# A change to a kernel

A Trainium2 kernel in Tile. Each change is traced through the code before it is run; then its result is given, and at the end why.

## The inputs

From the reference program:

~~~python
D_MODEL = 2048
BATCH = 1
SEQ = 256
DEPTH = 1
MEM_LEN = 256
HEAD_DIM = 128
CONV_WIDTH = D_MODEL // 2
ATTN_WIDTH = D_MODEL - CONV_WIDTH
N_ATTN_HEADS = ATTN_WIDTH // HEAD_DIM
CONV_KERNEL = 31
MOBA_BLOCK = 256
MOBA_TOPK = 3
MOBA_Q_CHUNK = 16
N_XATTN_HEADS = 4
XATTN_HEAD_DIM = 128
XATTN_WIDTH = N_XATTN_HEADS * XATTN_HEAD_DIM
D_FF = 5632
ROPE_THETA = 10000.0
RMS_EPS = 1e-6
LN_EPS = 1e-5
FFN_RES_SCALE = 0.5
IN_PROJ_WIDTH = 2 * CONV_WIDTH + 3 * ATTN_WIDTH
NEG_INF = -1e30
kernel_name = 'hybrid_conformer_moba_macaron_layer'
_drawn_inputs = setup_inputs
def setup_inputs(seed: int = 0) -> dict:
    key = jax.random.key(seed)
    ks = jax.random.split(key, 26)
    L = DEPTH
    def w(k, shape, fan_in):
        return jax.random.normal(k, shape, jnp.float32) * (fan_in ** -0.5)
    def gain(k, n):
        return 1.0 + 0.05 * jax.random.normal(k, (L, n), jnp.float32)
    def small(k, shape):
        return 0.02 * jax.random.normal(k, shape, jnp.float32)
    return {
        'x': jax.random.normal(ks[0], (BATCH, SEQ, D_MODEL), jnp.float32),
        'mem': jax.random.normal(ks[1], (BATCH, MEM_LEN, D_MODEL), jnp.float32),
        'ffn1_pre_g': gain(ks[2], D_MODEL),
        'ffn1_w_gu': w(ks[3], (L, D_MODEL, 2 * D_FF), D_MODEL),
        'ffn1_w_down': w(ks[4], (L, D_FF, D_MODEL), D_FF),
        'ffn1_post_g': gain(ks[5], D_MODEL),
        'mix_pre_g': gain(ks[6], D_MODEL),
        'w_in': w(ks[7], (L, D_MODEL, IN_PROJ_WIDTH), D_MODEL),
        'conv_w_dw': w(ks[8], (L, CONV_KERNEL, CONV_WIDTH), CONV_KERNEL),
        'conv_b_dw': small(ks[9], (L, CONV_WIDTH)),
        'conv_ln_g': gain(ks[10], CONV_WIDTH),
        'conv_ln_b': small(ks[11], (L, CONV_WIDTH)),
        'w_out': w(ks[12], (L, CONV_WIDTH + ATTN_WIDTH, D_MODEL), CONV_WIDTH + ATTN_WIDTH),
        'mix_post_g': gain(ks[13], D_MODEL),
        'xattn_pre_g': gain(ks[14], D_MODEL),
        'mem_g': gain(ks[15], D_MODEL),
        'xattn_w_q': w(ks[16], (L, D_MODEL, XATTN_WIDTH), D_MODEL),
        'xattn_w_kv': w(ks[17], (L, D_MODEL, 2 * XATTN_WIDTH), D_MODEL),
        'xattn_w_o': w(ks[18], (L, XATTN_WIDTH, D_MODEL), XATTN_WIDTH),
        'xattn_post_g': gain(ks[19], D_MODEL),
        'ffn2_pre_g': gain(ks[20], D_MODEL),
        'ffn2_w_gu': w(ks[21], (L, D_MODEL, 2 * D_FF), D_MODEL),
        'ffn2_w_down': w(ks[22], (L, D_FF, D_MODEL), D_FF),
        'ffn2_post_g': gain(ks[23], D_MODEL),
    }
def setup_inputs(seed=0):
    import zlib
    import numpy as np
    out = dict(_drawn_inputs(seed))
    spreads = {}
    factors = {'conv_ln_b': 4.165, 'ffn2_pre_g': 2.994, 'ffn2_post_g': 4.301}
    for name, (base, spread) in spreads.items():
        noise = np.random.default_rng([zlib.crc32(name.encode()), seed]).standard_normal(out[name].shape)
        drawn = base * np.exp(spread * noise) if base else spread * noise
        out[name] = __import__('jax').numpy.asarray(drawn.astype(out[name].dtype))
    for name, factor in factors.items():
        out[name] = (out[name] * factor).astype(out[name].dtype)
    return out
~~~

## The kernel

This version passes the check below. Parts that the changes do not touch are left out, as marked.

~~~python
from collections import deque
from contextlib import ExitStack
import concourse.bass as bass
import concourse.tile as tile
from concourse import mybir
from concourse._compat import with_exitstack
F32 = mybir.dt.float32
F32R = mybir.dt.float32r
AF = mybir.ActivationFunctionType
ALU = mybir.AluOpType
AX = mybir.AxisListType
P = 128
S = 256
D = 2048
KT = D // P
DFF = 5632
NG = DFF // 512
KF = DFF // P
TAPS = 31
HEADS = 8
XH = 4
RMS_EPS = 1e-6
LN_EPS = 1e-5
SCALE = 128.0 ** -0.5
RAW, HI, LO, TMP = 4, 4, 3, 2
STEP_DVE, STEP_ACT, STEP_POOL = 1.2, 1.3, 2.4
TAIL = 3
KV_AT1 = [36, 37, 38, 39]
KV_AT2 = [6, 7, 8, 9]
M_COS, M_SIN, M_MASK, M_W = 0, 256, 512, 896
M_PROD = M_W + 8 * TAPS
S_G1, S_GM, S_GX, S_GMEM, S_G2 = 0, 16, 32, 48, 64
S_CW, S_CB, S_LG, S_LB = 80, 80 + 8 * TAPS, 88 + 8 * TAPS, 96 + 8 * TAPS
S_W = 104 + 8 * TAPS
class Background:
    def __init__(self):
        self.main = deque()
        self.dve = deque()
        self.pool = deque()
        self.credit = [0.0, 0.0, 0.0]
    def add(self, fn, dve=0.0, act=0.0, pool=0.0):
        self.main.append((fn, dve, act, pool))
    def cut(self):
        self.main.append(None)
    def urgent(self, pieces):
        for fn, dve, act in reversed(pieces):
            self.main.appendleft(None)
            self.main.appendleft((fn, dve, act, 0.0))
    def spend(self, dve, act, pool):
        for n, c in enumerate((dve, act, pool)):
            self.credit[n] -= c
    def step(self):
        self.credit = [min(c + d, d) for c, d in zip(self.credit, (STEP_DVE, STEP_ACT, STEP_POOL))]
        while self.main:
            p = self.main.popleft()
            if p is None:
                break
            p[0]()
            self.spend(*p[1:])
        while self.dve and self.credit[0] > 0:
            self.dve.popleft()()
            self.spend(0.4, 0.0, 0.0)
        while self.pool and self.credit[1] > 0 and self.credit[2] > 0:
            self.pool.popleft()()
            self.spend(0.0, 0.4, 0.7)
    def flush(self):
        while self.main:
            p = self.main.popleft()
            if p is not None:
                p[0]()
    def flush_taps(self):
        while self.dve or self.pool:
            for q in (self.dve, self.pool):
                if q:
                    q.popleft()()
class Weights:
    def __init__(self, nc, pool, chunk, sm):
        self.nc, self.pool, self.chunk, self.sm = nc, pool, chunk, sm
        self.entries = []
        self.raw, self.hi, self.lo = {}, {}, {}
        self.n_raw = self.n_hi = self.n_lo = self.pos = 0
        self.marks = []
        self.limit = None
    def add(self, src, gains=None, key=None):
        self.entries.append((src, gains, key))
    def load(self, upto):
        while self.n_raw < min(upto + 1, len(self.entries)):
            t = self.pool.tile([P, 1024], F32, name="raw", bufs=RAW)
            src = self.entries[self.n_raw][0]
            for c in (slice(0, 512), slice(512, 1024)) if self.n_raw == 0 else (slice(0, 1024),):
                self.nc.sync.dma_start(t[:, c], src[:, c])
            self.raw[self.n_raw] = t
            self.n_raw += 1
    def parts(self, i):
        gains = self.entries[i][1]
        if gains is None:
            return [(slice(0, 1024), None)]
        n = 1024 // len(gains)
        return [(slice(e * n, (e + 1) * n), self.sm[:, g:g + 1]) for e, g in enumerate(gains)]
    def split_hi(self, upto):
        while self.n_hi < min(upto + 1, len(self.entries)):
            i = self.n_hi
            self.load(i)
            key = self.entries[i][2]
            if key is not None:
                c = self.chunk().rearrange("p a b c -> p (a b c)")
                self.hi[key] = c[:, 0:1024]
                self.lo[key] = c[:, 1024:2048]
            else:
                key = i
                self.hi[key] = self.pool.tile([P, 1024], F32R, name="hi", bufs=HI)
            for c, g in self.parts(i):
                if g is None:
                    self.nc.scalar.activation(self.hi[key][:, c], self.raw[i][:, c], AF.Copy)
                else:
                    self.nc.scalar.activation(self.hi[key][:, c], self.raw[i][:, c], AF.Copy, scale=g)
            self.n_hi += 1
    def split_lo(self, upto):
        while self.n_lo < min(upto + 1, len(self.entries)):
            i = self.n_lo
            self.split_hi(i)
            key = self.entries[i][2]
            if key is None:
                key = i
                self.lo[key] = self.pool.tile([P, 1024], F32R, name="lo", bufs=LO)
            raw = self.raw.pop(i)
            for c, g in self.parts(i):
                h = self.hi[key][:, c].bitcast(F32)
                if g is None:
                    self.nc.vector.tensor_tensor(self.lo[key][:, c], raw[:, c], h, ALU.subtract)
                else:
                    self.nc.vector.scalar_tensor_tensor(self.lo[key][:, c], raw[:, c], g, h,
                                                        ALU.mult, ALU.subtract)
            self.n_lo += 1
    def ahead(self, hi=None, lo=None):
        i = self.pos
        hi = HI - 1 if hi is None else hi
        lo = LO - 1 if lo is None else lo
        top = len(self.entries) if self.limit is None else self.limit
        self.split_hi(min(i + hi, top + HI - TAIL))
        self.split_lo(min(i + lo, top))
        self.load(self.n_lo - 1 + RAW)
    def mark(self):
        self.marks.append(len(self.entries) - 1)
    def take(self):
        while self.entries[self.pos][2] is not None:
            self.pos += 1
        i = self.pos
        self.split_lo(i)
        self.pos += 1
        return self.hi.pop(i), self.lo.pop(i)
    def held(self, key):
        return self.hi.pop(key), self.lo.pop(key)
@with_exitstack
def layer_kernel(ctx: ExitStack, tc: tile.TileContext, x, mem, eye, consts, smalls, post_g,
                 f1_gu, f1_down, w_in, w_out, x_q, x_k, x_v, x_o, f2_gu, f2_down, out):
    nc = tc.nc
    cp = ctx.enter_context(tc.tile_pool(name="cp", bufs=1))
    wp = ctx.enter_context(tc.tile_pool(name="wp", bufs=3))
    ap = ctx.enter_context(tc.tile_pool(name="ap", bufs=1))
    pp = ctx.enter_context(tc.tile_pool(name="pp", bufs=8, space=bass.MemoryType.PSUM))
    ctx.enter_context(tc.manual_schedule())
    bg = Background()
    def bank():
        return pp.tile([P, 512], F32, name="ps")
    def tmp():
        return ap.tile([P, 512], F32, name="tmp", bufs=TMP)
    def chunk(dt=F32R):
        if dt == F32R:
            return ap.tile([P, 4, 2, 256], F32R, tag="chunk", bufs=15, name="ck")
        return ap.tile([P, 2048], F32, tag="chunk", bufs=15, name="cf")
    def scal(n=1):
        return ap.tile([P, n], F32, name=f"scal{n}", bufs=10)
    def two(v):
        return v.rearrange("p (a b) -> p a b", a=2)
    def bc2(rb):
        return rb[:, None, :].to_broadcast([P, 2, 256])
    h = cp.tile([P, 2, D], F32, name="h")
    ident = cp.tile([P, P], F32, name="ident")
    nc.scalar.dma_start(ident, eye)
    sm = cp.tile([P, S_W], F32, name="sm")
    nc.scalar.dma_start(sm[:, 0:S_CW], smalls[:, 0:S_CW])
    warm = cp.tile([P, 1], F32, name="warm")
    nc.vector.memset(warm, 1.0)
    nc.scalar.activation(warm, warm, AF.Silu)
    ones = cp.tile([P, P], F32, name="ones")
    nc.vector.memset(ones, 1.0)
    eps = cp.tile([P, 2], F32, name="eps")
    nc.vector.memset(eps[:, 0:1], RMS_EPS)
    nc.vector.memset(eps[:, 1:2], LN_EPS)
    W = Weights(nc, wp, chunk, sm)
    def add_ffn(gu, down, gain, extra):
        for g in range(NG):
            for k in range(KT):
                W.add(gu[g, k], [gain + k] * (2 if len(W.entries) == 0 else 1))
        for hf in range(2):
            for k in range(KF):
                W.add(down[hf, k])
                extra(hf, k)
        W.mark()
    def kv_extra(half, hf, k, at):
        if hf == 1 and k in at:
            u = at.index(k)
            W.add(x_k[half, u], [S_GMEM + 4 * u + e for e in range(4)], ("k", half, u))
    add_ffn(f1_gu, f1_down, S_G1, lambda hf, k: kv_extra(0, hf, k, KV_AT1))
    for n in range(32):
        u = 2 * (n % 8)
        W.add(w_in[n // 16, n % 16], [S_GM + u, S_GM + u + 1])
    for g in (3, 2, 4):
        for k in range(KT):
            W.add(w_in[g, k], [S_GM + k])
    for hf in range(2):
        for k in range(KT):
            W.add(w_out[hf, k])
            kv_extra(1, hf, k, KV_AT2)
    W.mark()
    for u in range(8):
        W.add(x_q[u], [S_GX + 2 * u, S_GX + 2 * u + 1])
    for u in range(8):
        W.add(x_v[u // 4, u % 4], [S_GMEM + 4 * (u % 4) + e for e in range(4)])
        if u >= 2:
            W.add(x_o[(u - 2) // 4, (u - 2) % 4], None, ("o", u - 2))
    for u in (6, 7):
        W.add(x_o[u // 4, u % 4], None, ("o", u))
    add_ffn(f2_gu, f2_down, S_G2, lambda hf, k: None)
    def step(mm, k):
        W.ahead()
        hi, lo = W.take()
        mm(k, hi, lo)
        bg.step()
    def rsqrt_of(ssq, n, eps_col, scale):
        s1 = ssq
        if n > 1:
            s1 = scal()
            nc.vector.reduce_sum(s1, ssq, axis=AX.X)
        s2 = scal()
        nc.scalar.activation(s2, s1, AF.Sqrt, bias=eps[:, eps_col:eps_col + 1], scale=scale)
        r = scal()
        nc.vector.reciprocal(r, s2)
        return r
    def transposes(src):
        ps = bank()
        for i in range(4):
            nc.tensor.transpose(ps[:, i * P:(i + 1) * P], src[:, i * P:(i + 1) * P], ident)
        return ps.rearrange("p (k s) -> p k s", k=4)
    def square_sum(src, dst):
        junk = tmp()
        nc.scalar.activation(junk[:, :src.shape[-1]], src, AF.Square, accum_out=dst)
    def make_hi(hi, src):
        nc.scalar.activation(hi, src, AF.Copy)
    def make_lo(lo, src, hi):
        nc.vector.tensor_tensor(lo, src, hi.bitcast(F32), ALU.subtract)
    class Rows:
        def __init__(self, src):
            self.src = src
            self.xT = [None] * 4
            self.ps = {}
            self.ssq = [scal(4) for _ in range(2)]
        def tr(self, t, c):
            if self.xT[c] is None:
                self.xT[c] = chunk()
            self.ps[t, c] = transposes(self.src(t, c))
        def part(self, t, c, e):
            return self.xT[c][:, :, e, t * P:(t + 1) * P]
        def hi(self, t, c):
            make_hi(self.part(t, c, 0), self.ps[t, c])
        def lo(self, t, c):
            make_lo(self.part(t, c, 1), self.ps.pop((t, c)), self.part(t, c, 0))
        def sq(self, t, c):
            square_sum(self.src(t, c), self.ssq[t][:, c:c + 1])
        def rstd(self):
            self.rs = [rsqrt_of(self.ssq[t], 4, 0, 1.0 / D) for t in range(2)]
        def diag(self):
            self.dg = tmp()[:, 0:256]
            for t in range(2):
                nc.vector.tensor_scalar(self.dg[:, t * P:(t + 1) * P], ident, self.rs[t], None, ALU.mult)
        def bcast(self):
            ps = bank()
            nc.tensor.matmul(ps[:, :256], ones, self.dg, start=True, stop=True)
            self.rb = ap.tile([P, 256], F32, name="rb", bufs=2)
            nc.scalar.copy(self.rb, ps[:, :256])
        def x(self, k):
            return self.xT[k // 4][:, k % 4]
        def queue_chunk(self, c, before=None):
            for t in range(2):
                if before is not None:
                    bg.add(lambda t=t: before(t, c), dve=0.66)
                bg.add(lambda t=t: self.tr(t, c))
            bg.cut()
            for t in range(2):
                bg.add(lambda t=t: self.hi(t, c), act=0.5)
                bg.add(lambda t=t: self.lo(t, c), dve=0.6)
            bg.cut()
        def queue_sq(self, c):
            for t in range(2):
                bg.add(lambda t=t: self.sq(t, c), act=0.6)
        def queue_norm(self, done=0):
            for c in range(done, 4):
                self.queue_sq(c)
                bg.cut()
            bg.add(self.rstd, dve=0.4, act=0.4)
            bg.add(self.diag, dve=0.4)
            bg.cut()
            bg.add(self.bcast, act=0.4)
            bg.cut()
    def h_rows(t, c):
        return h[:, t, c * 512:(c + 1) * 512]
    def proj_T(regions, first, last, hi, lo, xk, parts_first=False):
        if parts_first:
            for e in range(2):
                for j, (ps, o) in enumerate(regions):
                    nc.tensor.matmul(ps[:, o:o + 256], hi[:, j * P:(j + 1) * P], xk[:, e, :],
                                     start=first and o == 0 and e == 0, stop=False, skip_group_check=True)
            for j, (ps, o) in enumerate(regions):
                nc.tensor.matmul(ps[:, o:o + 256], lo[:, j * P:(j + 1) * P], xk[:, 0, :],
                                 start=False, stop=last, skip_group_check=True)
            return
        for j, (ps, o) in enumerate(regions):
            w = hi[:, j * P:(j + 1) * P]
            nc.tensor.matmul(ps[:, o:o + 256], w, xk[:, 0, :], start=first and o == 0, stop=False,
                             skip_group_check=True)
            nc.tensor.matmul(ps[:, o:o + 256], w, xk[:, 1, :], start=False, stop=False,
                             skip_group_check=True)
        for j, (ps, o) in enumerate(regions):
            nc.tensor.matmul(ps[:, o:o + 256], lo[:, j * P:(j + 1) * P], xk[:, 0, :],
                             start=False, stop=last, skip_group_check=True)
    def proj(pss, first, last, hi, lo, xk, t, n0=0):
        xh = xk[:, 0, t * P:(t + 1) * P]
        xl = xk[:, 1, t * P:(t + 1) * P]
        cols = [slice((n0 + n) * 512, (n0 + n + 1) * 512) for n in range(len(pss))]
        for ps, c in zip(pss, cols):
            nc.tensor.matmul(ps, xh, hi[:, c], start=first, stop=False)
        for ps, c in zip(pss, cols):
            nc.tensor.matmul(ps, xl, hi[:, c], start=False, stop=False)
        for ps, c in zip(pss, cols):
            nc.tensor.matmul(ps, xh, lo[:, c], start=False, stop=last)
    def regions_of(pss):
        return [(b, o) for b in pss for o in (0, 256)]
    class Post:
        def __init__(self, row, factor):
            self.gb = chunk(F32)
            nc.scalar.dma_start(self.gb, bass.AP(tensor=post_g.tensor, offset=post_g.offset + row * D,
                                                 ap=[[0, P], [1, D]]))
            self.factor = factor
            self.ssq = [scal(4) for _ in range(2)]
            self.fg = [None, None]
            self.rs = [None, None]
        def cols(self, t, c):
            if self.fg[c // 2] is None:
                self.fg[c // 2] = ap.tile([P, 2, 1024], F32, tag="fg", bufs=2, name="fg")
            return self.fg[c // 2][:, t, (c % 2) * 512:(c % 2 + 1) * 512]
        def gain(self, t, c, ps):
            nc.vector.tensor_tensor(self.cols(t, c), ps, self.gb[:, c * 512:(c + 1) * 512], ALU.mult)
        def square(self, t, c, ps):
            square_sum(ps, self.ssq[t][:, c:c + 1])
        def early(self, t):
            s1 = scal()
            nc.vector.reduce_sum(s1, self.ssq[t][:, 0:3], axis=AX.X)
            self.bias = scal()
            nc.vector.tensor_scalar(self.bias, s1, self.factor / D, self.factor * RMS_EPS, ALU.mult, ALU.add)
        def rstd(self, t):
            s2 = scal()
            nc.scalar.activation(s2, self.ssq[t][:, 3:4], AF.Sqrt, bias=self.bias, scale=self.factor / D)
            self.rs[t] = scal()
            nc.vector.reciprocal(self.rs[t], s2)
        def update(self, t, c):
            nc.vector.scalar_tensor_tensor(h_rows(t, c), self.cols(t, c), self.rs[t], h_rows(t, c),
                                           ALU.mult, ALU.add)
    def down(nk, lhs, post, hook=None, tail=TAIL, keep=False):
        for hf in range(2):
            pss = [[bank() for _ in range(2)] for _ in range(2)]
            held = []
            def mm(k, hi, lo):
                if hf == 1 and k >= nk - tail:
                    held.append((k, hi, lo))
                    return
                for t in range(2):
                    proj(pss[t], k == 0, k == nk - 1, hi, lo, lhs(k), t)
# ... lines 379 to 396 left out
        W.limit = None
# ... lines 398 to 405 left out
        return pss[1]
    def boundary(post, last, rows, fillers):
        fillers = deque(fillers)
        def fill():
            if fillers:
                fillers.popleft()()
# ... lines 412 to 440 left out
        queue_rest(post, rows)
    def queue_rest(post, rows, early=False):
        for c in (2, 3):
            if not early:
# ... lines 445 to 450 left out
            bg.add(lambda c=c: rows.lo(0, c), dve=0.6)
            bg.add(lambda c=c: rows.tr(1, c))
            bg.cut()
            bg.add(lambda c=c: rows.hi(1, c), act=0.5)
            bg.add(lambda c=c: rows.lo(1, c), dve=0.6)
        rows.queue_sq(2)
        bg.cut()
        rows.queue_norm(3)
    def warm_sqrt():
        nc.scalar.activation(scal(), eps[:, 0:1], AF.Sqrt)
    def queue_gate(G, U, rows, hi_, lo_):
        box = []
        def gate():
            box.append(tmp())
            nc.vector.tensor_tensor(two(box[0]), two(G), bc2(rows.rb), ALU.mult)
            nc.scalar.activation(box[0], box[0], AF.Silu)
        def product():
            s = box[0]
            nc.vector.tensor_tensor(s, U, s, ALU.mult)
            nc.vector.tensor_tensor(two(s), two(s), bc2(rows.rb), ALU.mult)
            make_hi(hi_, two(s))
        bg.add(gate, dve=0.6, act=0.5)
        bg.cut()
        bg.add(product, dve=1.2, act=0.5)
        bg.cut()
        bg.add(lambda: make_lo(lo_, two(box[0]), hi_), dve=0.6)
    def gate_up(rows):
        hT = []
        for g in range(NG):
            G = [bank() for _ in range(2)]
            U = [bank() for _ in range(2)]
            def mm(k, hi, lo):
                proj_T(regions_of(G + U), k == 0, k == KT - 1, hi, lo, rows.x(k), g == 0 and k == 0)
            for k in range(KT):
                step(mm, k)
            ck = chunk()
            hT.append(ck)
            for i in range(2):
                queue_gate(G[i], U[i], rows, ck[:, 2 * i:2 * i + 2, 0, :], ck[:, 2 * i:2 * i + 2, 1, :])
            bg.cut()
        return hT
    def softmax(srcs, dsts, d):
        nm, ss, r = scal(2), scal(2), scal(2)
        def peak():
            for t in range(2):
                nc.vector.reduce_max(nm[:, t:t + 1], srcs[t], axis=AX.X, negate=True)
            for t in range(2):
                nc.scalar.activation(dsts[t], srcs[t], AF.Exp, bias=nm[:, t:t + 1], accum_out=ss[:, t:t + 1])
        def scale():
            nc.vector.reciprocal(r, ss)
            for t in range(2):
                nc.vector.tensor_scalar(dsts[t], dsts[t], r[:, t:t + 1], None, ALU.mult)
        return peak, scale
    mem_rows = []
    def mem_prep():
        raws = [chunk(F32) for _ in range(2)]
        for t in range(2):
            nc.scalar.dma_start(raws[t], mem[t * P:(t + 1) * P, :])
        m = Rows(lambda t, c: raws[t][:, c * 512:(c + 1) * 512])
        mem_rows.append(m)
        for _ in range(3):
            bg.cut()
        for c in range(4):
            m.queue_chunk(c)
        m.queue_norm()
    kT = [ap.tile([P, 2, 256], F32, name="kT0"), None]
    def kv_k(half):
        box = []
        def piece(u):
            if u == 0:
                box.append(bank())
            ps = box[0]
            hi, lo = W.held(("k", half, u))
            for e in range(4):
                k = 4 * u + e
                proj_T([(ps, 0), (ps, 256)], k == 0, k == KT - 1, hi[:, e * 256:], lo[:, e * 256:],
                       mem_rows[0].x(k))
            if u == 3:
                nc.vector.tensor_tensor(kT[half], two(ps), bc2(mem_rows[0].rb), ALU.mult)
        return [lambda u=u: piece(u) for u in range(4)]
    rows = Rows(h_rows)
    for c in range(4):
        for t in range(2):
            nc.sync.dma_start(h_rows(t, c), x[t * P:(t + 1) * P, c * 512:(c + 1) * 512])
        W.load(c)
    nc.scalar.dma_start(sm[:, S_CW:S_W], smalls[:, S_CW:S_W])
    for t in range(2):
        rows.tr(t, 0)
    rows.hi(0, 0)
    nc.vector.tensor_copy(rows.part(1, 0, 0), rows.ps[1, 0])
    for t in range(2):
        rows.lo(t, 0)
    for c in range(1, 4):
        rows.queue_chunk(c)
    rows.queue_norm()
    def ffn1_hook(hf, k):
        if hf == 1 and k == 8:
            mem_prep()
    hT = gate_up(rows)
    post = Post(0, 4.0)
    last = down(KF, lambda k: hT[k // 4][:, k % 4], post, ffn1_hook)
    rows = Rows(h_rows)
    boundary(post, last, rows, kv_k(0))
    mx = chunk(F32)
    nc.scalar.dma_start(mx[:, 0:M_W], consts)
    cosr = mx[:, M_COS:M_COS + 256]
    sinr = mx[:, M_SIN:M_SIN + 256]
    mask = mx[:, M_MASK:M_MASK + 384]
    whalf = mx[:, M_W:M_W + 8 * TAPS]
    def tables():
        nc.vector.tensor_tensor(cosr, cosr, rows.rb, ALU.mult)
        nc.vector.tensor_tensor(sinr, sinr, rows.rb, ALU.mult)
        nc.vector.tensor_scalar(whalf, sm[:, S_CW:S_CW + 8 * TAPS], 0.5, None, ALU.mult)
    bg.add(tables, dve=1.0)
    bg.cut()
    yv = ap.tile([P, 2048], F32, tag="fg", bufs=2, name="yv").rearrange("p (c s) -> p c s", c=8)
    cv = ap.tile([P, 2048], F32, tag="fg", bufs=2, name="cv").rearrange("p (c s) -> p c s", c=8)
# ... lines 568 to 584 left out
    def in_group():
        pss = [bank() for _ in range(4)]
        def mm(k, hi, lo):
            proj_T(regions_of(pss), k == 0, k == KT - 1, hi, lo, rows.x(k))
        for k in range(KT):
            step(mm, k)
        return pss
    def glu_group(q):
        pss = [bank() for _ in range(2)]
        def mm(u, hi, lo):
            for e in range(2):
                k = 2 * u + e
                proj_T(regions_of(pss), k == 0, k == KT - 1, hi[:, e * 512:], lo[:, e * 512:], rows.x(k))
        for u in range(8):
            step(mm, u)
        box = []
        def gate():
            box.append(tmp())
            nc.vector.tensor_tensor(two(box[0]), two(pss[1]), bc2(rows.rb), ALU.mult)
            nc.scalar.activation(box[0], box[0], AF.Tanh, scale=0.5)
        def product():
            nc.vector.scalar_tensor_tensor(box[0], box[0], 1.0, pss[0], ALU.add, ALU.mult)
            nc.gpsimd.tensor_tensor(yv[:, 2 * q:2 * q + 2, :], two(box[0]), bc2(rows.rb), ALU.mult)
            for s in range(TAPS):
                bg.dve.append(lambda s=s: tap_dve(2 * q, s))
                bg.pool.append(lambda s=s: tap_pool(2 * q + 1, s))
        bg.add(gate, dve=0.6, act=0.5)
        bg.cut()
        bg.add(product, dve=0.7, pool=1.2)
        bg.cut()
    def queue_rope(pss, dst, on_dve):
        for n, i in enumerate((0, 2, 1, 3)):
            sw = [None]
            def swap(i=i, sw=sw):
                sw[0] = tmp()
                nc.scalar.copy(sw[0][0:64], pss[i][64:128])
                nc.scalar.copy(sw[0][64:128], pss[i][0:64])
            def turn(i=i, sw=sw):
                d = dst[:, i * 512:(i + 1) * 512]
                nc.vector.tensor_tensor(two(d), two(pss[i]), bc2(cosr), ALU.mult)
                nc.gpsimd.tensor_tensor(two(sw[0]), two(sw[0]), bc2(sinr), ALU.mult)
                (nc.vector if on_dve else nc.gpsimd).tensor_tensor(d, d, sw[0], ALU.add)
# ... lines 627 to 633 left out
    def attn_stages(hh):
# ... lines 635 to 647 left out
        def soft():
            pr = att[0][:, o:o + 384]
            nc.vector.scalar_tensor_tensor(pr, st["s"][:, 0:384], SCALE, mask, ALU.mult, ALU.add)
            st["p"] = [pr[:, 0:P], pr[:, P:384]]
            st["sm"] = softmax(st["p"], st["p"], None)
            st["sm"][0]()
        def scale():
            st["sm"][1]()
        def turn():
# ... lines 657 to 682 left out
    def queue_ln():
# ... lines 684 to 688 left out
        def sums():
            nc.gpsimd.tensor_tensor(two(acc), cv[:, 0:2, :], cv[:, 2:4, :], ALU.add)
            for i in (4, 6):
                nc.gpsimd.tensor_tensor(two(acc), two(acc), cv[:, i:i + 2, :], ALU.add)
        def means():
            st["m"] = mps = bank()
            for e in range(2):
                nc.tensor.matmul(mps[:, :256], ones, acc[:, e * 256:(e + 1) * 256], start=e == 0, stop=e == 1)
            nc.vector.tensor_scalar(mean, mps[:, :256], 1.0 / 1024, None, ALU.mult)
# ... lines 698 to 704 left out
        def squares():
            st["v"] = bank()
            for e in range(2):
                nc.tensor.matmul(st["v"][:, :256], ones, acc[:, e * 256:(e + 1) * 256], start=e == 0, stop=e == 1)
        def spread():
            nc.scalar.activation(sd, st["v"][:, :256], AF.Sqrt, bias=eps[:, 1:2], scale=1.0 / 1024)
            nc.vector.reciprocal(rv, sd)
        def act(i):
            cc = cv[:, 2 * i:2 * i + 2, :]
            nc.vector.tensor_tensor(cc, cc, bc2(rv), ALU.mult)
# ... lines 715 to 719 left out
        bg.add(sums, pool=3.7)
# ... lines 721 to 723 left out
        bg.add(means, dve=0.3)
# ... lines 725 to 731 left out
        bg.add(spread, dve=1.7, act=0.4)
# ... lines 733 to 736 left out
    def split_conv():
        def first():
            cT[0:2] = [chunk(), chunk()]
        def hi(i):
            c = slice(2 * (i % 2), 2 * (i % 2) + 2)
            make_hi(cT[i // 2][:, c, 0, :], cv[:, 2 * i:2 * i + 2, :])
        def lo(i):
            c = slice(2 * (i % 2), 2 * (i % 2) + 2)
            make_lo(cT[i // 2][:, c, 1, :], cv[:, 2 * i:2 * i + 2, :], cT[i // 2][:, c, 0, :])
# ... lines 746 to 752 left out
    pss = in_group()
# ... lines 754 to 756 left out
    def mm_v(k, hi, lo):
        for t in range(2):
            proj(vps[t], k == 0, k == KT - 1, hi, lo, rows.x(k), t)
# ... lines 760 to 767 left out
    def v_rows(t):
        for n in range(2):
            nc.vector.tensor_scalar(vm[:, t, n * 512:(n + 1) * 512], vps[t][n], rows.rs[t], None, ALU.mult)
    bg.urgent([(lambda t=t: v_rows(t), 1.2, 0.0) for t in range(2)])
    queue_heads(range(4))
    for _ in range(2):
        bg.cut()
    split_conv()
    pss = in_group()
# ... lines 777 to 781 left out
    post = Post(1, 1.0)
    last = down(KT, lambda k: cT[k // 4][:, k % 4], post)
    rows = Rows(h_rows)
# ... lines 785 to 789 left out
    def mm_q(u, hi, lo):
        for e in range(2):
            k = 2 * u + e
            proj_T(regions_of(qps), k == 0, k == KT - 1, hi[:, e * 512:], lo[:, e * 512:], rows.x(k))
# ... lines 794 to 802 left out
    def x_scores(hh):
        q = qx[:, hh * 256:(hh + 1) * 256]
        stx[hh] = sps = bank()
        for t in range(2):
            nc.tensor.matmul(sps[:, t * 256:(t + 1) * 256], q[:, t * P:(t + 1) * P], kT[hh // 2][:, hh % 2, :],
                             start=True, stop=True)
    def x_soft(hh):
        pr = [px[:, hh * 512 + t * 256:hh * 512 + (t + 1) * 256] for t in range(2)]
        stx["f", hh] = softmax([stx[hh][:, t * 256:(t + 1) * 256] for t in range(2)], pr, None)
        stx["p", hh] = pr
        stx["f", hh][0]()
    def x_turn(hh):
        tv = two(bank())
        for t in range(2):
            for kt in range(2):
                nc.tensor.transpose(tv[:, kt, t * P:(t + 1) * P], stx["p", hh][t][:, kt * P:(kt + 1) * P], ident)
        nc.scalar.copy(two(pxT[:, hh * 512:(hh + 1) * 512]), tv)
# ... lines 820 to 841 left out
    def v_out(c):
        for t in range(2):
            nc.vector.tensor_scalar(vx[:, c, t], vps[c][:, t * 256:(t + 1) * 256], mem_rows[0].rs[t], None,
                                    ALU.mult)
# ... lines 846 to 853 left out
    post = Post(2, 1.0)
    def x_values(hh):
        o_ = bank()
        for t in range(2):
            nc.tensor.matmul(o_[:, :256], vx[:, hh // 2, t, (hh % 2) * P:(hh % 2 + 1) * P],
                             pxT[:, hh * 512 + t * 256:hh * 512 + (t + 1) * 256], start=t == 0, stop=t == 1)
        make_hi(oT[:, hh, 0, :], o_[:, :256])
        make_lo(oT[:, hh, 1, :], o_[:, :256], oT[:, hh, 0, :])
# ... lines 862 to 866 left out
    for hf in range(2):
# ... lines 868 to 870 left out
    rows = Rows(h_rows)
# ... lines 872 to 907 left out
    hT = gate_up(rows)
    post = Post(3, 4.0)
    first, last = down(KF, lambda k: hT[k // 4][:, k % 4], post, keep=True)
    def store(t, c):
        nc.sync.dma_start(out[0, t * P:(t + 1) * P, c * 512:(c + 1) * 512], h_rows(t, c))
    def update_pool(t, c):
        v = tmp()
        nc.scalar.activation(v, post.cols(t, c), AF.Copy, scale=post.rs[t])
        nc.gpsimd.tensor_tensor(h_rows(t, c), h_rows(t, c), v, ALU.add)
# ... lines 917 to 932 left out
    update_pool(1, 1)
    post.gain(1, 3, last[1])
    post.update(1, 2)
    store(1, 2)
    store(1, 1)
    post.update(1, 3)
    store(1, 3)
def _arrange(i):
    import numpy as np
    def cols(g):
        return np.asarray(g).reshape(-1, P).T
    def gu(w):
        return w.reshape(KT, P, 2, NG, 512).transpose(3, 0, 1, 2, 4).reshape(NG, KT, P, 1024)
    def halves(w, nk):
        return w.reshape(nk, P, 2, 1024).transpose(2, 0, 1, 3)
    def quads(w):
        return w.reshape(4, 4, P, 2, 256).transpose(3, 0, 2, 1, 4).reshape(2, 4, P, 1024)
    def pairs(w):
        return w.reshape(8, 2, P, 512).transpose(0, 2, 1, 3).reshape(8, P, 1024)
    w = {n: np.asarray(a) for n, a in i.items()}
    inv = (1.0 / (10000.0 ** (np.arange(0, 128, 2, dtype=np.float32) / np.float32(128)))).astype(np.float32)
    ang = (np.arange(S, dtype=np.float32)[None, :] * inv[:, None]).astype(np.float32)
    cos, sin = np.cos(ang), np.sin(ang)
    mask = np.zeros((P, 384), np.float32)
    mask[:, 0:P] = mask[:, 256:] = np.where(np.arange(P)[None, :] <= np.arange(P)[:, None], 0.0, -1e30)
    consts = np.concatenate([np.concatenate([cos, cos]),
                             np.concatenate([-sin, sin]), mask], axis=1).astype(np.float32)
    cw = w["conv_w_dw"][0].reshape(TAPS, 8, P).transpose(2, 1, 0).reshape(P, 8 * TAPS)
    smalls = np.concatenate([cols(w["ffn1_pre_g"][0]), cols(w["mix_pre_g"][0]), cols(w["xattn_pre_g"][0]),
                             cols(w["mem_g"][0]), cols(w["ffn2_pre_g"][0]), cw, cols(w["conv_b_dw"][0]),
                             cols(w["conv_ln_g"][0]), cols(w["conv_ln_b"][0])], axis=1)
    post = np.concatenate([w["ffn1_post_g"], w["mix_post_g"], w["xattn_post_g"], w["ffn2_post_g"]], axis=0)
    wi = w["w_in"][0].reshape(KT, P, 5, 1024)
    a, g, q, k, v = (wi[:, :, n] for n in range(5))
    ag = np.stack([a, g]).reshape(2, 8, 2, P, 4, 256).transpose(4, 1, 3, 2, 0, 5).reshape(2, KT, P, 1024)
    w_in = np.stack([ag[0], ag[1], v,
                     np.concatenate([q[..., :512], k[..., :512]], -1),
                     np.concatenate([q[..., 512:], k[..., 512:]], -1)])
    kv = w["xattn_w_kv"][0]
    return [("x", w["x"][0]), ("mem", w["mem"][0]), ("eye", np.eye(P, dtype=np.float32)), ("consts", consts), ("smalls", smalls), ("post_g", post),
            ("f1_gu", gu(w["ffn1_w_gu"][0])), ("f1_down", halves(w["ffn1_w_down"][0], KF)),
            ("w_in", w_in), ("w_out", halves(w["w_out"][0], KT)),
            ("x_q", pairs(w["xattn_w_q"][0])), ("x_k", quads(kv[:, :512])), ("x_v", quads(kv[:, 512:])),
            ("x_o", halves(w["xattn_w_o"][0], XH)),
            ("f2_gu", gu(w["ffn2_w_gu"][0])), ("f2_down", halves(w["ffn2_w_down"][0], KF))]
def kernel(**inputs):
    import numpy as np
    import concourse.bacc as _bacc
    import concourse.tile as _tile
    from concourse import mybir as _mybir
    from concourse.bass_utils import run_bass_kernel_spmd as _run
    nc = _bacc.Bacc("TRN2", target_bir_lowering=False, num_devices=1)
    arrays, args = {}, []
    for name, a in _arrange(inputs):
        a = np.ascontiguousarray(a)
        arrays[f"in_{name}_dram"] = a
        args.append(nc.dram_tensor(f"in_{name}_dram", a.shape, _mybir.dt.from_np(a.dtype),
                                   kind="ExternalInput").ap())
    args.append(nc.dram_tensor("out_0_dram", (1, S, D), F32, kind="ExternalOutput").ap())
# ... lines 992 to 996 left out
~~~

## The check

Each version is built for the chip and then run in the instruction-level simulator with its race detector on. The run must end, and the outputs must be finite and agree with the reference within bounds. A version can fail by a data race, a semaphore race, a deadlock, NaN or inf, wrong values, a read of memory that it has not written, or a refusal by the build. The simulator fills memory that was never written with NaN and refuses most reads of bytes that still belong to an earlier tile. Tile gives a tile its slot at its first write; tiles of one tag take their slots in the order in which the code first writes them, while other ready work may be reordered; a deadlock over slots is found when the kernel is built.

## Change 1, to the kernel above

~~~diff
--- before.py
+++ after.py
@@ -25,6 +25,8 @@
 RAW, HI, LO, TMP = 4, 4, 3, 2
 STEP_DVE, STEP_ACT, STEP_POOL = 1.2, 1.3, 2.4
 TAIL = 3
+X_AT = [0, 1, 3, 5]
+MEM_AT = [20, 22, 24, 26]
 KV_AT1 = [36, 37, 38, 39]
 KV_AT2 = [6, 7, 8, 9]
 M_COS, M_SIN, M_MASK, M_W = 0, 256, 512, 896
@@ -77,43 +79,53 @@
     def __init__(self, nc, pool, chunk, sm):
         self.nc, self.pool, self.chunk, self.sm = nc, pool, chunk, sm
         self.entries = []
-        self.raw, self.hi, self.lo = {}, {}, {}
+        self.raw, self.hi, self.lo, self.chunks = {}, {}, {}, {}
         self.n_raw = self.n_hi = self.n_lo = self.pos = 0
         self.marks = []
         self.limit = None
-    def add(self, src, gains=None, key=None):
-        self.entries.append((src, gains, key))
+    def add(self, src, gains=(None,), key=None, rows=False, loads=1):
+        self.entries.append((src, gains, key, rows, loads))
     def load(self, upto):
         while self.n_raw < min(upto + 1, len(self.entries)):
             t = self.pool.tile([P, 1024], F32, name="raw", bufs=RAW)
-            src = self.entries[self.n_raw][0]
-            for c in (slice(0, 512), slice(512, 1024)) if self.n_raw == 0 else (slice(0, 1024),):
-                self.nc.sync.dma_start(t[:, c], src[:, c])
+            src, loads = self.entries[self.n_raw][0], self.entries[self.n_raw][4]
+            n = 1024 // loads
+            for e in range(loads):
+                self.nc.sync.dma_start(t[:, e * n:(e + 1) * n], src[:, e * n:(e + 1) * n])
             self.raw[self.n_raw] = t
             self.n_raw += 1
-    def parts(self, i):
-        gains = self.entries[i][1]
-        if gains is None:
-            return [(slice(0, 1024), None)]
+    def parts(self, i, whole):
+        _, gains, _, rows, _ = self.entries[i]
+        raw = self.raw[i]
         n = 1024 // len(gains)
-        return [(slice(e * n, (e + 1) * n), self.sm[:, g:g + 1]) for e, g in enumerate(gains)]
+        for e, g in enumerate(gains):
+            src = raw[:, e * n:(e + 1) * n]
+            if rows:
+                m = 4 // len(gains)
+                src = src.rearrange("p (k s) -> p k s", k=m)
+                dst = whole[:, e * m:(e + 1) * m]
+            else:
+                dst = whole[:, e * n:(e + 1) * n]
+            yield src, dst, None if g is None else self.sm[:, g:g + 1]
     def split_hi(self, upto):
         while self.n_hi < min(upto + 1, len(self.entries)):
             i = self.n_hi
             self.load(i)
-            key = self.entries[i][2]
-            if key is not None:
+            _, _, key, rows, _ = self.entries[i]
+            if rows:
+                self.chunks[key] = c = self.chunk()
+                self.hi[key], self.lo[key] = c[:, :, 0, :], c[:, :, 1, :]
+            elif key is not None:
                 c = self.chunk().rearrange("p a b c -> p (a b c)")
-                self.hi[key] = c[:, 0:1024]
-                self.lo[key] = c[:, 1024:2048]
+                self.hi[key], self.lo[key] = c[:, 0:1024], c[:, 1024:2048]
             else:
                 key = i
                 self.hi[key] = self.pool.tile([P, 1024], F32R, name="hi", bufs=HI)
-            for c, g in self.parts(i):
+            for src, dst, g in self.parts(i, self.hi[key]):
                 if g is None:
-                    self.nc.scalar.activation(self.hi[key][:, c], self.raw[i][:, c], AF.Copy)
+                    self.nc.scalar.activation(dst, src, AF.Copy)
                 else:
-                    self.nc.scalar.activation(self.hi[key][:, c], self.raw[i][:, c], AF.Copy, scale=g)
+                    self.nc.scalar.activation(dst, src, AF.Copy, scale=g)
             self.n_hi += 1
     def split_lo(self, upto):
         while self.n_lo < min(upto + 1, len(self.entries)):
@@ -123,14 +135,13 @@
             if key is None:
                 key = i
                 self.lo[key] = self.pool.tile([P, 1024], F32R, name="lo", bufs=LO)
-            raw = self.raw.pop(i)
-            for c, g in self.parts(i):
-                h = self.hi[key][:, c].bitcast(F32)
+            his = self.parts(i, self.hi[key])
+            for (src, dst, g), (_, hi, _) in zip(self.parts(i, self.lo[key]), his):
                 if g is None:
-                    self.nc.vector.tensor_tensor(self.lo[key][:, c], raw[:, c], h, ALU.subtract)
+                    self.nc.vector.tensor_tensor(dst, src, hi.bitcast(F32), ALU.subtract)
                 else:
-                    self.nc.vector.scalar_tensor_tensor(self.lo[key][:, c], raw[:, c], g, h,
-                                                        ALU.mult, ALU.subtract)
+                    self.nc.vector.scalar_tensor_tensor(dst, src, g, hi.bitcast(F32), ALU.mult, ALU.subtract)
+            self.raw.pop(i)
             self.n_lo += 1
     def ahead(self, hi=None, lo=None):
         i = self.pos
@@ -152,7 +163,7 @@
     def held(self, key):
         return self.hi.pop(key), self.lo.pop(key)
 @with_exitstack
-def layer_kernel(ctx: ExitStack, tc: tile.TileContext, x, mem, eye, consts, smalls, post_g,
+def layer_kernel(ctx: ExitStack, tc: tile.TileContext, x, mem, eye, consts, smalls, post_g, xt, memt,
                  f1_gu, f1_down, w_in, w_out, x_q, x_k, x_v, x_o, f2_gu, f2_down, out):
     nc = tc.nc
     cp = ctx.enter_context(tc.tile_pool(name="cp", bufs=1))
@@ -177,9 +188,8 @@
         return rb[:, None, :].to_broadcast([P, 2, 256])
     h = cp.tile([P, 2, D], F32, name="h")
     ident = cp.tile([P, P], F32, name="ident")
-    nc.scalar.dma_start(ident, eye)
     sm = cp.tile([P, S_W], F32, name="sm")
-    nc.scalar.dma_start(sm[:, 0:S_CW], smalls[:, 0:S_CW])
+    nc.sync.dma_start(sm[:, 0:S_CW], smalls[:, 0:S_CW])
     warm = cp.tile([P, 1], F32, name="warm")
     nc.vector.memset(warm, 1.0)
     nc.scalar.activation(warm, warm, AF.Silu)
@@ -190,9 +200,10 @@
     nc.vector.memset(eps[:, 1:2], LN_EPS)
     W = Weights(nc, wp, chunk, sm)
     def add_ffn(gu, down, gain, extra):
-        for g in range(NG):
-            for k in range(KT):
-                W.add(gu[g, k], [gain + k] * (2 if len(W.entries) == 0 else 1))
+        for g in range(2 * NG):
+            for u in range(8):
+                extra(-1, 8 * g + u)
+                W.add(gu[g, u], [gain + 2 * u, gain + 2 * u + 1], loads=2 if len(W.entries) == 1 else 1)
         for hf in range(2):
             for k in range(KF):
                 W.add(down[hf, k])
@@ -202,7 +213,15 @@
         if hf == 1 and k in at:
             u = at.index(k)
             W.add(x_k[half, u], [S_GMEM + 4 * u + e for e in range(4)], ("k", half, u))
-    add_ffn(f1_gu, f1_down, S_G1, lambda hf, k: kv_extra(0, hf, k, KV_AT1))
+    def first_extra(hf, k):
+        kv_extra(0, hf, k, KV_AT1)
+        if hf == -1 and k in X_AT:
+            c = X_AT.index(k)
+            W.add(xt[c], [None] * (2 if c == 0 else 1), ("x", c), True, 2 if c == 0 else 1)
+        if hf == 1 and k in MEM_AT:
+            c = MEM_AT.index(k)
+            W.add(memt[c], key=("m", c), rows=True)
+    add_ffn(f1_gu, f1_down, S_G1, first_extra)
     for n in range(32):
         u = 2 * (n % 8)
         W.add(w_in[n // 16, n % 16], [S_GM + u, S_GM + u + 1])
@@ -219,9 +238,9 @@
     for u in range(8):
         W.add(x_v[u // 4, u % 4], [S_GMEM + 4 * (u % 4) + e for e in range(4)])
         if u >= 2:
-            W.add(x_o[(u - 2) // 4, (u - 2) % 4], None, ("o", u - 2))
+            W.add(x_o[(u - 2) // 4, (u - 2) % 4], key=("o", u - 2))
     for u in (6, 7):
-        W.add(x_o[u // 4, u % 4], None, ("o", u))
+        W.add(x_o[u // 4, u % 4], key=("o", u))
     add_ffn(f2_gu, f2_down, S_G2, lambda hf, k: None)
     def step(mm, k):
         W.ahead()
@@ -251,8 +270,9 @@
     def make_lo(lo, src, hi):
         nc.vector.tensor_tensor(lo, src, hi.bitcast(F32), ALU.subtract)
     class Rows:
-        def __init__(self, src):
+        def __init__(self, src, key=None):
             self.src = src
+            self.key = key
             self.xT = [None] * 4
             self.ps = {}
             self.ssq = [scal(4) for _ in range(2)]
@@ -280,17 +300,9 @@
             self.rb = ap.tile([P, 256], F32, name="rb", bufs=2)
             nc.scalar.copy(self.rb, ps[:, :256])
         def x(self, k):
+            if self.key is not None:
+                return W.chunks[self.key, k // 4][:, k % 4]
             return self.xT[k // 4][:, k % 4]
-        def queue_chunk(self, c, before=None):
-            for t in range(2):
-                if before is not None:
-                    bg.add(lambda t=t: before(t, c), dve=0.66)
-                bg.add(lambda t=t: self.tr(t, c))
-            bg.cut()
-            for t in range(2):
-                bg.add(lambda t=t: self.hi(t, c), act=0.5)
-                bg.add(lambda t=t: self.lo(t, c), dve=0.6)
-            bg.cut()
         def queue_sq(self, c):
             for t in range(2):
                 bg.add(lambda t=t: self.sq(t, c), act=0.6)
@@ -305,16 +317,7 @@
             bg.cut()
     def h_rows(t, c):
         return h[:, t, c * 512:(c + 1) * 512]
-    def proj_T(regions, first, last, hi, lo, xk, parts_first=False):
-        if parts_first:
-            for e in range(2):
-                for j, (ps, o) in enumerate(regions):
-                    nc.tensor.matmul(ps[:, o:o + 256], hi[:, j * P:(j + 1) * P], xk[:, e, :],
-                                     start=first and o == 0 and e == 0, stop=False, skip_group_check=True)
-            for j, (ps, o) in enumerate(regions):
-                nc.tensor.matmul(ps[:, o:o + 256], lo[:, j * P:(j + 1) * P], xk[:, 0, :],
-                                 start=False, stop=last, skip_group_check=True)
-            return
+    def proj_T(regions, first, last, hi, lo, xk):
         for j, (ps, o) in enumerate(regions):
             w = hi[:, j * P:(j + 1) * P]
             nc.tensor.matmul(ps[:, o:o + 256], w, xk[:, 0, :], start=first and o == 0, stop=False,
@@ -460,34 +463,57 @@
         nc.scalar.activation(scal(), eps[:, 0:1], AF.Sqrt)
     def queue_gate(G, U, rows, hi_, lo_):
         box = []
+        def add_parts(pss):
+            s = tmp()
+            for i, ps in enumerate(pss):
+                c = slice(i * 256, (i + 1) * 256)
+                nc.scalar.copy(s[:, c], ps[:, 256:512])
+                nc.vector.tensor_tensor(s[:, c], ps[:, 0:256], s[:, c], ALU.add)
+            box.append(s)
         def gate():
-            box.append(tmp())
-            nc.vector.tensor_tensor(two(box[0]), two(G), bc2(rows.rb), ALU.mult)
+            add_parts(G)
+            nc.vector.tensor_tensor(two(box[0]), two(box[0]), bc2(rows.rb), ALU.mult)
+        def silu():
             nc.scalar.activation(box[0], box[0], AF.Silu)
+            nc.gpsimd.tensor_tensor(two(box[0]), two(box[0]), bc2(rows.rb), ALU.mult)
         def product():
-            s = box[0]
-            nc.vector.tensor_tensor(s, U, s, ALU.mult)
-            nc.vector.tensor_tensor(two(s), two(s), bc2(rows.rb), ALU.mult)
-            make_hi(hi_, two(s))
-        bg.add(gate, dve=0.6, act=0.5)
-        bg.cut()
-        bg.add(product, dve=1.2, act=0.5)
+            nc.vector.tensor_tensor(box[0], box[0], box[1], ALU.mult)
+            make_hi(hi_, two(box[0]))
+        bg.add(gate, dve=1.3, act=0.8)
+        bg.cut()
+        bg.add(silu, act=0.5, pool=1.2)
+        bg.add(lambda: add_parts(U), dve=0.7, act=0.8)
+        bg.cut()
+        bg.add(product, dve=0.6, act=0.5)
         bg.cut()
         bg.add(lambda: make_lo(lo_, two(box[0]), hi_), dve=0.6)
+        bg.cut()
     def gate_up(rows):
         hT = []
-        for g in range(NG):
-            G = [bank() for _ in range(2)]
-            U = [bank() for _ in range(2)]
-            def mm(k, hi, lo):
-                proj_T(regions_of(G + U), k == 0, k == KT - 1, hi, lo, rows.x(k), g == 0 and k == 0)
-            for k in range(KT):
-                step(mm, k)
-            ck = chunk()
-            hT.append(ck)
-            for i in range(2):
-                queue_gate(G[i], U[i], rows, ck[:, 2 * i:2 * i + 2, 0, :], ck[:, 2 * i:2 * i + 2, 1, :])
-            bg.cut()
+        for g in range(2 * NG):
+            pss = [bank() for _ in range(4)]
+            def mm(u, hi, lo):
+                for e in range(2):
+                    k = 2 * u + e
+                    xk = rows.x(k)
+                    ws = [slice(e * 512 + j * P, e * 512 + (j + 1) * P) for j in range(4)]
+                    if g == 0 and k == 0:
+                        for f in range(2):
+                            for ps, w in zip(pss, ws):
+                                nc.tensor.matmul(ps[:, f * 256:(f + 1) * 256], hi[:, w], xk[:, f, :], start=f == 0,
+                                                 stop=False, skip_group_check=True)
+                    else:
+                        for ps, w in zip(pss, ws):
+                            nc.tensor.matmul(ps, hi[:, w], xk, start=k == 0, stop=False, skip_group_check=True)
+                    for ps, w in zip(pss, ws):
+                        nc.tensor.matmul(ps[:, 256:512], lo[:, w], xk[:, 0, :], start=False, stop=k == KT - 1,
+                                         skip_group_check=True)
+            for u in range(8):
+                step(mm, u)
+            if g % 2 == 0:
+                hT.append(chunk())
+            c = slice(2 * (g % 2), 2 * (g % 2) + 2)
+            queue_gate(pss[:2], pss[2:], rows, hT[-1][:, c, 0, :], hT[-1][:, c, 1, :])
         return hT
     def softmax(srcs, dsts, d):
         nm, ss, r = scal(2), scal(2), scal(2)
@@ -506,12 +532,10 @@
         raws = [chunk(F32) for _ in range(2)]
         for t in range(2):
             nc.scalar.dma_start(raws[t], mem[t * P:(t + 1) * P, :])
-        m = Rows(lambda t, c: raws[t][:, c * 512:(c + 1) * 512])
+        m = Rows(lambda t, c: raws[t][:, c * 512:(c + 1) * 512], "m")
         mem_rows.append(m)
         for _ in range(3):
             bg.cut()
-        for c in range(4):
-            m.queue_chunk(c)
         m.queue_norm()
     kT = [ap.tile([P, 2, 256], F32, name="kT0"), None]
     def kv_k(half):
@@ -528,20 +552,16 @@
             if u == 3:
                 nc.vector.tensor_tensor(kT[half], two(ps), bc2(mem_rows[0].rb), ALU.mult)
         return [lambda u=u: piece(u) for u in range(4)]
-    rows = Rows(h_rows)
+    rows = Rows(h_rows, "x")
+    W.ahead()
+    nc.sync.dma_start(ident, eye)
+    nc.sync.dma_start(sm[:, S_CW:S_W], smalls[:, S_CW:S_W])
     for c in range(4):
         for t in range(2):
-            nc.sync.dma_start(h_rows(t, c), x[t * P:(t + 1) * P, c * 512:(c + 1) * 512])
-        W.load(c)
-    nc.scalar.dma_start(sm[:, S_CW:S_W], smalls[:, S_CW:S_W])
-    for t in range(2):
-        rows.tr(t, 0)
-    rows.hi(0, 0)
-    nc.vector.tensor_copy(rows.part(1, 0, 0), rows.ps[1, 0])
-    for t in range(2):
-        rows.lo(t, 0)
-    for c in range(1, 4):
-        rows.queue_chunk(c)
+            bg.add(lambda t=t, c=c: nc.sync.dma_start(h_rows(t, c), x[t * P:(t + 1) * P, c * 512:(c + 1) * 512]))
+        bg.cut()
+        bg.cut()
+    bg.cut()
     rows.queue_norm()
     def ffn1_hook(hf, k):
         if hf == 1 and k == 8:
@@ -942,7 +962,10 @@
     def cols(g):
         return np.asarray(g).reshape(-1, P).T
     def gu(w):
-        return w.reshape(KT, P, 2, NG, 512).transpose(3, 0, 1, 2, 4).reshape(NG, KT, P, 1024)
+        w = w.reshape(8, 2, P, 2, 2 * NG, 256).transpose(4, 0, 2, 1, 3, 5)
+        return w.reshape(2 * NG, 8, P, 1024)
+    def turned(r):
+        return r.T.reshape(4, 4, P, S).transpose(0, 2, 1, 3).reshape(4, P, 1024)
     def halves(w, nk):
         return w.reshape(nk, P, 2, 1024).transpose(2, 0, 1, 3)
     def quads(w):
@@ -969,7 +992,7 @@
                      np.concatenate([q[..., :512], k[..., :512]], -1),
                      np.concatenate([q[..., 512:], k[..., 512:]], -1)])
     kv = w["xattn_w_kv"][0]
-    return [("x", w["x"][0]), ("mem", w["mem"][0]), ("eye", np.eye(P, dtype=np.float32)), ("consts", consts), ("smalls", smalls), ("post_g", post),
+    return [("x", w["x"][0]), ("mem", w["mem"][0]), ("eye", np.eye(P, dtype=np.float32)), ("consts", consts), ("smalls", smalls), ("post_g", post), ("xt", turned(w["x"][0])), ("memt", turned(w["mem"][0])),
             ("f1_gu", gu(w["ffn1_w_gu"][0])), ("f1_down", halves(w["ffn1_w_down"][0], KF)),
             ("w_in", w_in), ("w_out", halves(w["w_out"][0], KT)),
             ("x_q", pairs(w["xattn_w_q"][0])), ("x_k", quads(kv[:, :512])), ("x_v", quads(kv[:, 512:])),
~~~

### Trace

1. Hunks in order.
- Constants `X_AT`, `MEM_AT`: positions of new stream entries.
- `Weights`: entries gain `rows`, `loads`; `parts` yields source, destination, gain; row entries split into tag `chunk`, kept in `W.chunks`. Tags `raw`, `hi`, `lo`.
- Signature gains `xt`, `memt`; `ident` load moves later; `sm` loads move to sync.
- `add_ffn`: 22 groups of 8 entries; `first_extra` inserts x and mem chunks.
- `x_o` entries use the default gain.
- `Rows`: `key`; `queue_chunk` removed; `proj_T` loses `parts_first`.
- `queue_gate`: `add_parts`, two `tmp` tiles, four background steps.
- `gate_up`: four `ps` banks per 8 steps, 512-wide matmuls.
- `mem_prep`: no transposes.
- Prologue: loads of `h` become background pieces.
- `_arrange`: new `gu`, `turned`.

2. Layouts. `gu` gives axes (g, u, p, e, gate/up, 256), so column = e·512 + half·256 + c. `ws` j=0,1 are gate columns and j=2,3 up columns, matching `pss[:2], pss[2:]`. Gains `gain + 2u + e` cover 512 columns each, for k = 2u+e. Group g, bank i holds features 256g+128i, stored at chunk g//2, index 2(g%2)+i, which is k = 2g+i for `down`. g=21 gives chunk 10, indices 2 and 3, k=42, 43 < 44. `turned` gives (c, p, kk, s), row (4c+kk)·128+p. The indices agree.

3. `parts` for rows. x0: two gains, n=512, m=2, source [128,2,256], destination `whole[:, 2e:2e+2]` of the same shape. Other row entries: m=4, [128,4,256]. `self.raw.pop(i)` now follows the loop, so both generators find `self.raw[i]`.

4. Stream order: entry 0 x0, 1 gu0 (`len == 1`, two loads), 2 x1, 3 gu1, 4 gu2, 5 x2, 6 gu3, 7 gu4, 8 x3, 9 gu5. Is a chunk read before it is split? x1 is first read at u=2 (entry 4), x2 at u=4 (entry 7), x3 at u=6 (entry 10). `take` runs `split_lo(i)` over every entry up to i, so each is written first. First `ahead`: hi to 3, lo to 2, load to 6; raw 3..6 fill the four slots after raw 0..2 are released by their lo. After a skipped entry `pos` moves by 2 and `split_hi` reaches p+5 with raw p+3..p+6 already loaded. The mem chunks follow k=20..26 of hf=1, ahead of the K entries at 36..39 that `kv_k` takes with them.

5. Accumulation flags. g=0, k=0: f=0 has `start=True` on each of four separate banks, writing 0:256; f=1 writes 256:512 without start. The Trainium skill, PSUM — Partial Sum Buffer, states that the first flag clears the bits of the whole bank and that an unflagged matmul overwrites where bits are clear. So 256:512 is overwritten, then the lo matmul adds. Other groups start on the full 512 columns, one bank. Left half holds hi·xhi, right half hi·xlo + lo·xhi; `add_parts` sums them.

6. Operands. `nc.vector.tensor_tensor(s[:, c], ps[:, 0:256], s[:, c], ALU.add)` has one PSUM input. It reads `s[:, c]` written by the ScalarE copy, which orders the two reads of the bank. The GpSimd multiply touches `box[0]` and `rb`, both SBUF. `xk` is a contiguous [128,2,256] view, 512 moving columns.

7. Tag `chunk`, 15 slots: 4 x chunks + 11 hT = 15 at the end of `gate_up`. In hf=1, `gb`, 2 raws from k=8, 4 mem and 4 K chunks arrive while hT chunks release every four steps; at k≈24 the count is 5+1+2+4 = 12 at most. Tag `tmp`, 2 slots: `box[0]` and `box[1]` are live together, and both are last read (`product`, `make_lo`) before the next `gate` is written.

8. Background queue at the first `gate_up`, one `None` consumed per step:
- steps 0, 2, 4, 6: loads of `h`; steps 1, 3, 5, 7 empty;
- step 8: the extra `bg.cut()`;
- steps 9..12: `sq` for c=0..3, each after its load;
- step 13: `rstd`, `diag` (`ident` was loaded in the prologue);
- step 14: `bcast`;
- step 15: `gate` of g=0; step 16: `silu`, `add_parts(U)`; 17, 18 product and lo.

9. Banks over the same steps, `bufs=8`, one tag. g=0 writes four banks at step 0. A group now lasts 8 steps, so g=1 first writes four more at step 8. All eight are taken from step 8. Is one free at step 14? `bcast` runs `ps = bank()` and `nc.tensor.matmul(ps[:, :256], ones, self.dg, ...)`, a ninth tile. g=0's banks have had no reader yet: the first is `nc.scalar.copy(s[:, c], ps[:, 256:512])` at step 15. g=1's banks take matmuls through step 15 and are read at step 19. In the passing code the group lasted 16 steps and `bcast` fell at step 11, with four banks held.

10. Following the wait. The `bcast` matmul needs a slot, and the earliest release is g=0's bank 0, after the ScalarE copy and VectorE add of step 15. On ScalarE the code writes `nc.scalar.copy(self.rb, ps[:, :256])` ahead of that copy, and it waits on the `bcast` matmul. The PSUM page of the Trainium skill states that the ScalarE queue is strict FIFO and that matmuls start in program order. In written order the cycle is: matmul waits for a slot, slot waits for the step 15 copy, that copy sits behind the `rb` copy, which waits for the matmul. One escape exists: `add_parts(G)` does not read `rb`, and its `tmp` slot is free beside `dg`, so hoisting it above the `rb` copy breaks the cycle. The kernel runs under `tc.manual_schedule()` and places these background pieces by hand through `bg.step()`, which points to written order.

11. A second shortage follows. g=2 writes four banks at step 16, before `add_parts(U)` of g=0 is written in that step's background. This one has no engine cycle, since those copies wait on no later matmul. g=3 at step 24 finds g=1's banks read at steps 19 and 20.

12. Second FFN. Lines of `queue_rest`, and of the code ahead of the second `gate_up`, that fix the step of chunks 2, 3 and `bcast` are left out. `rows.x(8)` is now needed at step 4 and `rows.x(12)` at step 6.

13. Removed blocks. The transposes of x and mem go with their banks and the waits on `h` and `raws`; `sq` still reads both after their loads. `mem_rows[0].rb` and `rs` still come from `queue_norm`.

14. Weighing. Layouts, flags, operands and SBUF slots close. The open fault is the ninth bank at step 14 of the first `gate_up`: in written order it is a certain cycle over slots, met when the kernel is built, before any value is computed. Only a hoist of `add_parts(G)` above the `rb` copy would avoid it, and then nothing else printed fails. The forecast is a deadlock found at build.

Verdict before the run: it deadlocks (chance of passing: 30 in 100).

### Result

The version deadlocked.

~~~text
DeadlockException: Deadlock detected!
Tile ps_549 (needed by I-550, InstMatmult from kernel.py::299) is waiting for a slot of tag 'ps' (without tag= or offset=, a tile's tag is its name) of pool 'pp' (bufs=8); all of that tag's slots are held by ps_119, ps_120, ps_121, ps_122, ps_346, ps_347, ps_348, ps_349.
Tile raw_593 (needed by I-594, InstDMACopy from kernel.py::94) is waiting for a slot of tag 'raw' (without tag= or offset=, a tile's tag is its name) of pool 'wp' (bufs=4); all of that tag's slots are held by raw_464, raw_492, raw_531, raw_559.
If the tiles on a line above must be live at the same time, raise bufs= for their tag or give some of them another tag.
  line 1015, in kernel: with _tile.TileContext(nc) as tc:
~~~

## Trying a fix

Steps 9 and 10 found it: ps_549 is the `bcast` tile, waiting on PE at I-550; ps_119..122 are g=0's banks, ps_346..349 g=1's. raw_593 waits downstream. A repair must write `bcast` before g=1's first matmul; draining in `gate_up` covers both FFNs.

~~~diff
--- before.py
+++ after.py
@@ -511,4 +511,6 @@
             for u in range(8):
                 step(mm, u)
+            if g == 0:
+                bg.flush()
             if g % 2 == 0:
                 hT.append(chunk())
~~~

The flush writes the squares, `rstd`, `diag` and `bcast` after step 7, with four banks held, so `bcast` takes a fifth. The last bank of g=1 then waits only for the `rb` copy, and g=0's gate falls at step 8, with both halves read before g=2. All loads of `h` are already written by step 6. What remains is the second FFN's left-out queue: its chunk 3 must likely be split before step 6, which this patch does not move. Chance of passing: 76 in 100.

The patched version passed the check.

The run confirms that the build finds a slot for each `ps` tile and that the outputs agree; it was not run on a chip. The patch cures the fault for the check. It gives up an overlap: `bcast` and its squares no longer interleave with g=1's steps. That the flush is needed in the second FFN is a guess at left-out lines, which no run tested alone. The "must" before the patch is too strong: by the cycle of step 10, writing `add_parts(G)` of g=0 ahead of `bcast` by hand would also free a bank, though no run tried it.

## Why change 1 failed

Tag `ps` has `bufs=8`, and a tile keeps its slot until its last reader. Under a hand-placed schedule, the reader that frees a slot must not be written, on its own engine, behind an instruction that waits for the tile wanting that slot.

That rule comes from first-write slots and from engines that take their instructions in written order. Before the change the 16-step group protected these lines: `bcast` fell before a second group took banks.

On a chip. The build stops while the instructions are being ordered, so no program exists and nothing reaches a chip.

The trace in hindsight. Step 9 decided it, on the schedule of step 8; step 10 traced the cycle.

The result settles step 10's doubt, which was an inference from `tc.manual_schedule()`: no hoist of `add_parts(G)` freed a bank. Step 11's shortage at step 16 does not arise in the patched version, where g=0's banks are read at steps 8 and 9; its claim of no cycle there is not run. Step 12 rested on left-out lines. The pass covers the second FFN only together with the flush, so where its `bcast` would fall without it stays open. The pass bears out the layouts, flags and operands of steps 2 to 6, none of which the patch edits.

To carry over. When a change shortens a matmul group or delays queued background work under a hand-placed schedule, count the live tiles of the PSUM tag at each step where a group or a background piece takes a bank. If all slots are held, check whether the reader that would free one is written, on its own engine, behind an instruction that waits, directly or through other engines, for the tile that wants the slot.
